# A change to a kernel

A Trainium2 kernel in raw Bass. Each change is traced through the code before it is run; then its result is given, and at the end why.

## The inputs

From the reference program:

~~~python
D_MODEL = 2048
BATCH = 1
SEQ = 512
DEPTH = 1
DEC_BATCH = 8
DEC_SEQ = 4
PAST_LEN = 2048
PAGE_SIZE = 128
D_MIX = D_MODEL
N_GROUPS = 4
D_GROUP = D_MIX // N_GROUPS
HEAD_DIM = 64
N_HEADS_FOX = D_GROUP // HEAD_DIM
N_HEADS_SB = D_GROUP // HEAD_DIM
POOL_WINDOWS = (2, 4, 8, 16)
POOL_MAX = max(POOL_WINDOWS)
POOL_CH = D_GROUP // len(POOL_WINDOWS)
CONV_W = 4
LRU_BLOCKS = 8
LRU_BLOCK_DIM = D_GROUP // LRU_BLOCKS
LRU_C = 8.0
D_FF = 4 * D_MODEL
D_IN = 9 * D_GROUP + N_HEADS_FOX
QBLOCK = 128
FORGET_BIAS = 2.0
EPS = 1e-6
kernel_name = 'hybrid_pool_rglru_fox_stickbreak_step'
~~~

The reference program's inputs, by name, type and shape:

~~~text
x_prompt: float32 [1, 512, 2048]
x_sample: float32 [8, 4, 2048]
cache_fox_kv: float32 [1, 160, 128, 2, 8, 64]
cache_fox_logf: float32 [1, 160, 128, 8]
cache_sb_kv: float32 [1, 160, 128, 2, 8, 64]
state_pool: float32 [1, 8, 15, 512]
state_conv: float32 [1, 8, 3, 512]
state_lru: float32 [1, 8, 512]
page_table: int32 [8, 16]
norm1_g: float32 [1, 2048]
w_in: float32 [1, 2048, 4616]
pool_w: float32 [1, 4, 128, 128]
pool_scale: float32 [1, 512]
conv_w: float32 [1, 4, 512]
conv_b: float32 [1, 512]
lru_wa: float32 [1, 8, 64, 64]
lru_ba: float32 [1, 512]
lru_wx: float32 [1, 8, 64, 64]
lru_bx: float32 [1, 512]
lru_lambda: float32 [1, 512]
fox_bf: float32 [1, 8]
fox_q_g: float32 [1, 64]
fox_k_g: float32 [1, 64]
out_g: float32 [1, 2048]
w_out: float32 [1, 2048, 2048]
norm2_g: float32 [1, 2048]
w_up: float32 [1, 2048, 8192]
w_down: float32 [1, 8192, 2048]
~~~

## The kernel

This version passes the check below. Parts that the changes do not touch are left out, as marked.

~~~python
from contextlib import ExitStack
import numpy as np
import concourse.bass as bass
from concourse import mybir
F32 = mybir.dt.float32
F32R = mybir.dt.float32r
I32 = mybir.dt.int32
ALU = mybir.AluOpType
ACT = mybir.ActivationFunctionType
AX_X = mybir.AxisListType.X
P = 128
D_MODEL, D_GROUP, D_FF = 2048, 512, 8192
SEQ, DEC_BATCH, DEC_SEQ = 512, 8, 4
NEW = DEC_BATCH * DEC_SEQ
# ... lines 15 to 20 left out
PAGES = PAST // PAGE
POOL_PAGES = 160
HEADS, HEAD_DIM = 8, 64
PAIRS = HEADS // 2
KEYS = PAST + NEW
KT = D_MODEL // P
GT = D_GROUP // P
ROWS = 32
POOL_MAX, CONV_W = 16, 4
LRU_C = 8.0
EPS = 1e-6
MASKED = -1.0e30
CHUNK = 2048
IN_GROUPS, OUT_GROUPS, FF_CHUNKS = 9, 4, 16
C_IN = 1
C_OUT = C_IN + 4 * IN_GROUPS
C_MLP = C_OUT + 2 * OUT_GROUPS
CHUNKS = C_MLP + 8 * FF_CHUNKS
U_POOL, X_LRU, G_LRU, FQ, FK, FV, SQ, SK, SV = range(9)
Y_POOL, Y_LRU, Y_SB, Y_FOX = U_POOL, X_LRU, SQ, FQ
V_SLOTS, X_SLOTS = 4, 6
_W = [("norm1", 16), ("norm2", 16), ("out_g", 16), ("pool_scale", 4), ("conv_w", 16), ("conv_b", 4),
      ("ba", 4), ("bx", 4), ("lam", 4), ("fox_q", 1), ("fox_k", 1), ("fox_b", 1), ("head_row", 1)]
PARAM, _at = {}, 0
for _name, _n in _W:
    PARAM[_name] = _at
# ... lines 47 to 53 stand in the diff
    _at += _n
N_CONST = _at
_D = [("fox_new", DEC_BATCH * NEW), ("sb_new", DEC_BATCH * NEW), ("own_head", D_GROUP), ("spread", P),
      ("after", P), ("same_row", P), ("query", DEC_SEQ)]
DCONST, _at = {}, 0
for _name, _n in _D:
    DCONST[_name] = _at
    _at += _n
N_DCONST = _at
def build_step(nc, xT, weights, w_early, params, consts, dconsts, pool_w, lru_w, state_pool,
               state_conv, state_lru, fox_k, fox_v, sb_k, sb_v, logf_cache, page_rows, page_ids,
               y_out, kv_out, logf_out, pool_p, conv_p, lru_p, pool_s, conv_s, lru_s, part):
    ctx = ExitStack()
    BASE = 16512
    A_CONST = BASE
    A_RAW = A_CONST + 8192 + 4096 + 2176
    A_PROJ = A_RAW + 6 * CHUNK * 4
    SLOT = GT * TOK * 4
    A_ACT = A_PROJ + IN_GROUPS * SLOT
    A_END = 229344
    def at(name, shape, dt, offset):
        return nc.alloc_sbuf_tensor_at(name, shape, dt, offset=offset)
    class Region:
        def __init__(self, start, end):
            self.next, self.end = start, end
        def take(self, name, shape, dt=F32):
            size = int(np.prod(shape[1:])) * 4
            t = at(name, shape, dt, self.next)
            self.next += (size + 31) // 32 * 32
            assert self.next <= self.end, (name, self.next, self.end)
# ... lines 84 to 89 stand in the diff
    idx = r.take("idx", [P, 8], I32)
    ids = r.take("ids", [1, DEC_BATCH * PAGES], I32)
    stat = r.take("stat", [P, 2, 4])
    dstat = r.take("dstat", [P, 24])
    top = r.take("top", [1, P])
    r.end += 4096
    decay = r.take("decay", [P, 2, PAGE * 4 + NEW])
    r = Region(A_RAW, A_PROJ)
    w_raw = [r.take(f"w_raw{i}", [P, CHUNK]) for i in range(2)]
    w_hi, w_lo = [None, None], [None, None]
    for _i in (1, 0):
        w_hi[_i] = r.take(f"w_hi{_i}", [P, CHUNK], F32R)
        w_lo[_i] = r.take(f"w_lo{_i}", [P, CHUNK], F32R)
    proj = at("proj", [P, IN_GROUPS, GT, TOK], F32, A_PROJ)
    x_act = at("x_act", [P, KT, 2 * TOK], F32R, A_ACT)
    x_in = at("x_in", [P, KT, TOK], F32, A_PROJ + 5 * SLOT)
    x_sq = at("x_sq", [P, KT, TOK], F32, A_PROJ + SLOT)
    x_rs = at("x_rs", [P, TOK], F32, A_CONST + 8192 + 4096)
    r = Region(A_PROJ + FV * SLOT, A_PROJ + (FV + 1) * SLOT)
    psum_a = r.take("psum_a", [P, POOL_MAX + SEQ])
    psum_b = r.take("psum_b", [P, POOL_MAX + SEQ])
    pseq_a = r.take("pseq_a", [P, DEC_BATCH, POOL_MAX - 1 + DEC_SEQ])
    pseq_b = r.take("pseq_b", [P, DEC_BATCH, POOL_MAX - 1 + DEC_SEQ])
    pool_w_sb = r.take("pool_w_sb", [P, GT, P])
    r = Region(A_PROJ + SQ * SLOT, A_PROJ + (SQ + 1) * SLOT)
    ext_pool = r.take("ext_pool", [P, GT, DEC_BATCH, POOL_MAX - 1 + DEC_SEQ])
    pool_d = [r.take(f"pool_d{i}", [P, TOK]) for i in range(2)]
    ext_conv = r.take("ext_conv", [P, GT, DEC_BATCH, CONV_W - 1 + DEC_SEQ])
    r = Region(A_PROJ + SK * SLOT, A_PROJ + (SK + 1) * SLOT)
    lx = r.take("lx", [P, TOK])
    lr = r.take("lr", [P, TOK])
    li = r.take("li", [P, TOK])
    la = r.take("la", [P, TOK])
    r = Region(A_PROJ + SV * SLOT, A_PROJ + (SV + 1) * SLOT)
    lm = r.take("lm", [P, TOK])
    lru_w_sb = r.take("lru_w_sb", [P, 2, GT, P])
    seq_a = r.take("seq_a", [P, DEC_BATCH, DEC_SEQ + 1])
    seq_u = r.take("seq_u", [P, DEC_BATCH, DEC_SEQ + 1])
    seq_h = r.take("seq_h", [P, DEC_BATCH, DEC_SEQ + 1])
    h0 = r.take("h0", [P, GT, DEC_BATCH])
    last_h = r.take("last_h", [P, GT])
    seq_last = r.take("seq_last", [P, GT, DEC_BATCH])
    r = Region(A_PROJ + G_LRU * SLOT, A_PROJ + (G_LRU + 1) * SLOT)
    sq_tmp = r.take("sq_tmp", [P, TOK])
    rs_tmp = r.take("rs_tmp", [P, TOK])
    y_sum = r.take("y_sum", [P, TOK])
    y_rs = r.take("y_rs", [P, TOK])
    r = Region(A_RAW, A_PROJ)
# ... lines 138 to 144 stand in the diff
    v_tok = [r.take(f"v_tok{x}", [P, GT, D_GROUP]) for x in range(2)]
    q_pad = [r.take(f"q_pad{x}", [P, DEC_BATCH, PAIRS, ROWS]) for x in range(2)]
    v_new = [r.take(f"v_new{x}", [NEW, D_GROUP]) for x in range(2)]
    k_new = [r.take(f"k_new{x}", [P, PAIRS, NEW]) for x in range(2)]
    pf = [r.take(f"pf{i}", [P, SEQ]) for i in range(2)]
    pa = [r.take(f"pa{i}", [P, SEQ]) for i in range(2)]
    r = Region(A_PROJ + G_LRU * SLOT, A_PROJ + (G_LRU + 1) * SLOT)
    wo = [r.take(f"wo{i}", [P, 2 * GT, P]) for i in range(2)]
    r = Region(A_PROJ + FV * SLOT, A_PROJ + (FV + 1) * SLOT)
    ps = [r.take(f"ps{i}", [P, SEQ]) for i in range(2)]
    ptf = r.take("ptf", [P, SEQ])
    pts = r.take("pts", [P, SEQ])
    pt_new = r.take("pt_new", [NEW, P])
    r = Region(A_PROJ + SV * SLOT, A_PROJ + (SV + 1) * SLOT)
    d_p = r.take("d_p", [P, PAGE * 4 + NEW])
    d_l = r.take("d_l", [P, PAGE * 4 + NEW])
    pt_t = r.take("pt_t", [P, 4, P])
    o_own = r.take("o_own", [P, D_GROUP])
    d_r = at("d_r", [P, PAGE * 4 + NEW], F32, A_CONST + 8192 + 4096)
    hid = at("hid", [P, 2, GT, 2 * TOK], F32R, A_PROJ)
    x_res = at("x_res", [P, KT, TOK], F32, A_PROJ + 4 * SLOT)
    r = Region(A_PROJ + 8 * SLOT, A_ACT)
    n2_tmp = [r.take(f"n2_tmp{i}", [P, TOK]) for i in range(4)]
    r = Region(A_CONST + 8192, A_RAW)
    sum_tmp = [r.take(f"sum_tmp{i}", [P, TOK]) for i in range(2)]
    bank = ctx.enter_context(nc.psum_tensor("bank", [P, 8, 512], F32))
    spare = bank[:, 6:8, 0:HALF]
    def halves(x):
        return x.rearrange("p (h t) -> p h t", h=2)
    def high_of(row):
        return halves(row[:, 0:2 * SPAN])[:, :, 0:HALF]
    def low_a(row):
        return halves(row[:, 0:2 * SPAN])[:, :, HALF:SPAN]
    def low_b(row):
        return halves(row[:, 2 * SPAN:])
    def tile_of(n):
        return 3 * (n % 2)
# ... lines 182 to 187 stand in the diff
        return par[:, PARAM[name] + k:PARAM[name] + k + 1]
    minus_one = const[0:1, N_CONST - 1:N_CONST]
    def sem(name):
        return ctx.enter_context(nc.semaphore(name))
    par_in = sem("par_in")
    consts_in = sem("consts_in")
    x_loaded = [sem(f"x_loaded{i}") for i in range(4)]
    w_loaded = [sem(f"w_loaded{i}") for i in range(2)]
    w_high = sem("w_high")
    w_low = sem("w_low")
    strips = sem("strips")
    evac = sem("evac")
    extra = sem("extra")
    added = sem("added")
    squares = sem("squares")
    summed = sem("summed")
    sums_out = sem("sums_out")
    rstd = sem("rstd")
    x_squares = sem("x_squares")
    x_folds = sem("x_folds")
    scaled = sem("scaled")
    normed = sem("normed")
    y_high = sem("y_high")
    y_low = sem("y_low")
    relu_in = sem("relu_in")
# ... lines 213 to 217 left out
    stage_end = sem("stage_end")
    small_in = sem("small_in")
    ext_ready = sem("ext_ready")
    src_out = sem("src_out")
    early_outs = sem("early_outs")
    lam_ln = sem("lam_ln")
    vecs_ready = sem("vecs_ready")
    conv_ready = sem("conv_ready")
    spare_mm = sem("spare_mm")
    spare_read = sem("spare_read")
    gates_in = sem("gates_in")
    gates_sig = sem("gates_sig")
    decay_act = sem("decay_act")
    mult_sq = sem("mult_sq")
    mult_ready = sem("mult_ready")
    mult_done = sem("mult_done")
    gelu_in = sem("gelu_in")
    gelu_arg = sem("gelu_arg")
    gelu_tanh = sem("gelu_tanh")
    lru_y = sem("lru_y")
    lru_states = sem("lru_states")
    pool_diff = sem("pool_diff")
    table_in = sem("table_in")
    signs_in = sem("signs_in")
    lf_rows = sem("lf_rows")
# ... lines 243 to 248 stand in the diff
    head_norm = sem("head_norm")
    q_scaled = sem("q_scaled")
    v_turned = sem("v_turned")
    v_stored = sem("v_stored")
    q_cleared = sem("q_cleared")
    outs = sem("outs")
    kv_stored = sem("kv_stored")
    q_padded = sem("q_padded")
    decay_in = sem("decay_in")
    decay_sum = sem("decay_sum")
    decay_carry = sem("decay_carry")
    decay_copied = sem("decay_copied")
    decay_ready = sem("decay_ready")
    f_score, s_score = sem("f_score"), sem("s_score")
    f_max = sem("f_max")
    f_exp = sem("f_exp")
    f_prob, s_prob = sem("f_prob"), sem("s_prob")
    s_ln = sem("s_ln")
    s_diff = sem("s_diff")
    f_pt, s_pt = sem("f_pt"), sem("s_pt")
    f_ptsb, s_ptsb = sem("f_ptsb"), sem("s_ptsb")
    f_av, s_av = sem("f_av"), sem("s_av")
    f_y, s_y = sem("f_y"), sem("s_y")
    y_sq = sem("y_sq")
    y_mm = sem("y_mm")
# ... lines 274 to 324 left out
    def high_part(act, c0, i=0, step=0):
# ... lines 326 to 328 left out
        nc.scalar.activation(w_hi[c0 % 2][:], w_raw[c0 % 2][:], ACT.Copy).then_inc(w_high, 1)
    def low_part(dve, c0, i=0, step=0):
        dve.wait_ge(w_high, c0 + 1 + step * i)
        nc.vector.tensor_tensor(w_lo[c0 % 2][:], w_raw[c0 % 2][:], w_hi[c0 % 2][:].bitcast(F32),
                                ALU.subtract).then_inc(w_low, 1)
    def products(base, hi, lo, row, begin, end):
        spans = [(0, 0, SPAN), (1, SPAN, SPAN), (2, 2 * SPAN, 2 * THIRD)]
        def high():
            for b, t, n in spans:
                ins = nc.tensor.matmul(bank[:, base + b, 0:n], hi, row[:, t:t + n], start=begin, stop=end)
            return ins
        def low():
            for b, t, _ in spans[:2]:
                ins = nc.tensor.matmul(bank[:, base + b, 0:HALF], lo, row[:, t:t + HALF], start=False, stop=False)
# ... lines 343 to 385 left out
    def copy_extra(act, out, n, done, rows=P):
        act.wait_ge(strips, done)
        b = tile_of(n)
        nc.scalar.activation(out[:, :, 0:EXTRA], bank[0:rows, b:b + 2, HALF:SPAN], ACT.Copy)
        nc.scalar.activation(out[:, :, EXTRA:], halves(bank[0:rows, b + 2, 0:2 * THIRD]), ACT.Copy).then_inc(extra, 1)
# ... lines 391 to 394 left out
    def low_parts(row, src, s):
        x, hi = halves(src), high_of(row).bitcast(F32)
        nc.vector.tensor_tensor(low_a(row), x[:, :, 0:EXTRA], hi[:, :, 0:EXTRA], ALU.subtract)
        nc.vector.tensor_tensor(low_b(row), x[:, :, EXTRA:], hi[:, :, EXTRA:], ALU.subtract).then_inc(s, 1)
    def gained_low(row, src, gain, s):
        x, hi = halves(src), high_of(row).bitcast(F32)
        nc.vector.scalar_tensor_tensor(out=low_a(row), in0=x[:, :, 0:EXTRA], scalar=gain, in1=hi[:, :, 0:EXTRA],
                                       op0=ALU.mult, op1=ALU.subtract)
        nc.vector.scalar_tensor_tensor(out=low_b(row), in0=x[:, :, EXTRA:], scalar=gain, in1=hi[:, :, EXTRA:],
                                       op0=ALU.mult, op1=ALU.subtract).then_inc(s, 1)
# ... lines 405 to 416 left out
    def group_norm_act(act, own, src, jobs, tmp, j0, between):
        for j, (t0, n) in enumerate(jobs):
# ... lines 419 to 425 left out
            for t in range(t0, t0 + n):
                act.wait_ge(normed, t + 1)
                nc.scalar.activation(high_of(y_row(t)), halves(tmp[t % 2][:]), ACT.Copy).then_inc(y_high, 1)
# ... lines 429 to 457 left out
    def sum_channels(pe, src, j):
        if j > 0:
            pe.wait_ge(rstd, j)
        for h in range(2):
            ins = nc.tensor.matmul(spare[:, h], ones, src[:, h * HALF:h * HALF + HALF], start=True, stop=True)
# ... lines 463 to 473 left out
    UNITS = 4 * HEADS
# ... lines 475 to 487 left out
    def _(sp):
# ... lines 489 to 504 left out
        for q in range(4):
            sp.dma_start(x_in[:, 4 * q:4 * q + 4], xT[:, 4 * q:4 * q + 4]).then_inc(x_loaded[q], 16)
            if q == 0:
                sp.dma_start(const[:], consts).then_inc(consts_in, 16)
        load_chunk(sp, 1)
        for c in range(2, C_OUT):
            load_chunk(sp, c)
            if c == 4:
# ... lines 513 to 516 left out
                sp.dma_start(ext_pool[:, :, :, 0:POOL_MAX - 1], state_pool).then_inc(small_in, 16)
# ... lines 518 to 520 left out
            if c == 12:
                sp.wait_ge(scaled, 9)
                sp.dma_start(pool_p, proj[:, U_POOL, :, SEQ - POOL_MAX + 1:SEQ]).then_inc(src_out, 16)
# ... lines 524 to 531 left out
            if c == 24:
                sp.wait_ge(new_lf, 1)
                sp.wait_ge(lf_rows, 1)
                for b in range(DEC_BATCH):
                    r0 = ROWS * (b % 4) + ROWS - HEADS
                    k0 = 4 * PAGE + DEC_SEQ * b
                    sp.dma_start(decay[r0:r0 + HEADS, b // 4, k0:k0 + DEC_SEQ],
                                 logit[:, SEQ + DEC_SEQ * b:SEQ + DEC_SEQ * b + DEC_SEQ]).then_inc(decay_in, 16)
# ... lines 540 to 546 left out
        sp.dma_start(logf_out, logit[:]).then_inc(outs, 16)
# ... lines 548 to 608 left out
    def _(pool):
        own = Own(pool, pool_own)
        pool.wait_ge(par_in, 16)
        pool.wait_ge(consts_in, 16)
        pool.dma_start(idx[:], page_rows).then_inc(lf_gather, 16)
        pool.wait_ge(lf_gather, 16)
        own.then(nc.gpsimd.tensor_scalar(idx[:], idx[:], float(HEADS), par[:, PARAM["head_row"]:PARAM["head_row"] + 1],
# ... lines 616 to 618 left out
        PRE = POOL_MAX - 1
        own.then(nc.gpsimd.memset(psum_a[:, 0:POOL_MAX], 0.0))
        own.then(nc.gpsimd.memset(psum_b[:, 0:POOL_MAX], 0.0))
# ... lines 622 to 626 left out
        for g in range(GT):
# ... lines 628 to 633 left out
            own.then(nc.gpsimd.tensor_copy(psum_a[:, POOL_MAX:], u[:, 0:SEQ]))
# ... lines 635 to 637 left out
            a, b, sa, sb_ = psum_a, psum_b, pseq_a, pseq_b
            for level in range(g + 1):
                back = 2 ** level
                own.wait()
                own.then(nc.gpsimd.tensor_tensor(b[:, POOL_MAX:], a[:, POOL_MAX:],
                                                 a[:, POOL_MAX - back:POOL_MAX + SEQ - back], ALU.add))
                lo = 2 * back - 1
                own.then(nc.gpsimd.tensor_tensor(sb_[:, :, lo:], sa[:, :, lo:], sa[:, :, lo - back:PRE + DEC_SEQ - back],
                                                 ALU.add))
                a, b, sa, sb_ = b, a, sb_, sa
            own.wait()
            own.then(nc.gpsimd.tensor_scalar(d[:, 0:SEQ], a[:, POOL_MAX:], 1.0 / w, None, ALU.mult))
            own.then(nc.gpsimd.tensor_scalar(d[:, SEQ:].rearrange("p (b t) -> p b t", b=DEC_BATCH), sa[:, :, PRE:],
                                             1.0 / w, None, ALU.mult))
            own.wait()
            own.then(nc.gpsimd.tensor_tensor(d[:, 0:POOL_MAX], a[:, POOL_MAX:2 * POOL_MAX],
                                             cc("pool_rec", g * POOL_MAX, POOL_MAX), ALU.mult))
            own.wait()
            nc.gpsimd.tensor_tensor(d[:], d[:], u, ALU.subtract).then_inc(pool_diff, 1)
        pool.wait_ge(pool_diff, GT)
        own.then(nc.gpsimd.memset(decay[:, :, 4 * PAGE:], 0.0))
        own.wait()
        for j in range(8):
            nc.gpsimd.indirect_dma_start(decay[:, j // 4, PAGE * (j % 4):PAGE * (j % 4) + PAGE], None, logf_cache,
                                         bass.IndirectOffsetOnAxis(ap=idx[:, j:j + 1], axis=0)).then_inc(lf_gather, 16)
# ... lines 663 to 668 stand in the diff
        pool.sem_inc(q_cleared, 1)
        def load_values(u):
            b, x = divmod(u, 2)
            for c in range(4):
                n = 4 * u + c
                for j in range(4):
                    page = pool.value_load(ids[0:1, PAGES * b + 4 * j + c:PAGES * b + 4 * j + c + 1], min_val=0,
                                           max_val=POOL_PAGES - 1)
                    if j == 0 and n >= V_SLOTS:
                        pool.wait_ge(d_av, n - V_SLOTS + 1)
                    pool.dma_start(v_ring[:, n % V_SLOTS, j],
                                   (fox_v, sb_v)[x][bass.ds(page, 1)].rearrange("a p n -> (a p) n")
                                   ).then_inc(v_loaded[c], 16)
        pool.wait_ge(table_in, 16)
        for u in range(2 * DEC_BATCH):
            load_values(u)
        end_stage(pool, 2)
    @block.scalar
    def _(act):
        own = Own(act, act_own)
        def f(out, in_, func, **kw):
            return nc.scalar.activation(out, in_, func, **kw)
        act.wait_ge(par_in, 16)
        high_part(act, 0)
        for t in range(KT):
            act.wait_ge(x_loaded[t // 4], 16)
            f(high_of(x_act[:, t]), halves(x_in[:, t]), ACT.Copy, scale=pcol("norm1", t)).then_inc(a_high, 1)
# ... lines 696 to 705 left out
        def forget_log():
            lf_e = rs_tmp[0:HEADS]
            act.wait_ge(scaled, 1)
            own.then(f(lf_e, logit[:], ACT.Abs, bias=par[0:HEADS, PARAM["fox_b"]:PARAM["fox_b"] + 1]))
# ... lines 710 to 738 left out
        def pool_out(g):
            act.wait_ge(src_out, 32)
            act.wait_ge(spare_mm, SPARE["pool", g] + 1)
            f(halves(proj[:, Y_POOL, g]), spare, ACT.Copy, scale=pcol("pool_scale", g)).then_inc(spare_read, 1)
        def head_square(t):
            if t == 0:
                act.wait_ge(lru_y, GT)
                act.wait_ge(scaled, 21)
            else:
                act.wait_ge(spare_mm, SPARE["head", t - 1] + 1)
            f(sq_tmp[:], proj[:, (FQ, FK)[t // 4], t % 4], ACT.Square).then_inc(head_sq, 1)
        def head_root(t):
            act.wait_ge(spare_mm, SPARE["head", t] + 1)
            if t >= 1:
                act.wait_ge(head_norm, t)
            own.then(f(halves(rs_tmp[:]), spare, ACT.Ln, scale=1.0 / HEAD_DIM, bias=EPS))
            own.wait()
            f(rs_tmp[:], rs_tmp[:], ACT.Exp, scale=-0.5).then_inc(head_rs, 1)
        def early_root(p):
            act.wait_ge(y_mm, p + 1)
            f(halves(y_rs[:]), spare, ACT.Ln, scale=1.0 / D_GROUP, bias=EPS).then_inc(y_ln, 1)
            act.wait_ge(y_ln, p + 1)
            f(y_rs[:], y_rs[:], ACT.Exp, scale=-0.5).then_inc(y_root, 1)
        for c in range(C_OUT):
            g, step = lru_step(c)
            if c + 1 < C_OUT:
                high_part(act, c + 1)
            if c == 0:
                input_squares()
            if c == 1:
# ... lines 769 to 774 stand in the diff
                gate_sigmoids(g)
            if step == 3:
                input_scale(g)
            if step == 4:
                gelu_curve(g)
            if c in POOL_AT:
                pool_out(POOL_AT[c])
            if c >= HEAD_AT:
                head_square(c - HEAD_AT)
                if c - 1 in EARLY_AT:
                    early_root(EARLY_AT.index(c - 1))
                head_root(c - HEAD_AT)
            if c == 1 + GT * G_LRU:
                act.wait_ge(new_lf, 1)
            if c == 1 + GT * SQ:
                act.wait_ge(early_outs, 2 * 16)
                act.wait_ge(conv_ready, 2 * GT)
            if c == 1 + GT * SK:
                act.wait_ge(lru_y, GT)
            if c == 1 + GT * SV:
                act.wait_ge(early_outs, 4 * 16)
            if c == 0:
                copy_extra(act, halves(logit[:]), 0, 4, HEADS)
            else:
                copy_extra(act, halves(proj[:, (c - 1) // 4, (c - 1) % 4]), c, 4 * c + 4)
            if c == 1:
                root(act, own, x_rs[:], 0, KT)
        act.wait_ge(w_high, C_OUT)
        end_stage(act, 1)
        nc.scalar.preload_act_table_set("natural_log_exp_and_others")
        def v_store(n):
            act.wait_ge(v_turned, n + 1)
            x, tt = divmod(n, 5)
            if tt < 4:
                f(v_tok[x][:, tt], bank[:, 4 + n % 4], ACT.Copy).then_inc(v_stored, 1)
            else:
# ... lines 811 to 816 stand in the diff
            act.wait_ge(s_score, i + 1)
            a = pa[i % 2][:, 0:n]
            own.then(f(a, bank[:, 1, 0:n], ACT.Abs))
            own.wait()
            own.then(f(a, a, ACT.Exp, scale=-1.0))
            own.wait()
            f(a, a, ACT.Ln, bias=1.0).then_inc(s_ln, 1)
        def prompt_exp(i):
            n = (i % 4 + 1) * P
            act.wait_ge(f_max, i + 1)
            if i >= 2:
                act.wait_ge(f_pt, i - 1)
            f(pf[i % 2][:, 0:n], bank[:, 0, 0:n], ACT.Exp, bias=stat[:, i % 2, 0:1],
              accum_out=stat[:, i % 2, 1:2]).then_inc(f_exp, 1)
        def prompt_turned(k):
            n = (k % 4 + 1) * P
            act.wait_ge(s_pt, k + 1)
            if k >= 1:
                act.wait_ge(s_av, k)
            f(pts[:, 0:n], bank[:, 2, 0:n], ACT.Copy).then_inc(s_ptsb, 1)
        def prompt_weights(i):
            n = (i % 4 + 1) * P
            act.wait_ge(s_diff, i + 1)
            if i >= 2:
                act.wait_ge(s_pt, i - 1)
            f(ps[i % 2][:, 0:n], pa[i % 2][:, 0:n], ACT.Exp).then_inc(s_prob, 1)
        def prompt_out(k):
            h, q = divmod(k, 4)
            o = HEAD_DIM * ((h + 1) % 2)
            act.wait_ge(s_av, k + 1)
            f(proj[o:o + HEAD_DIM, Y_SB, h // 2, P * q:P * q + P], bank[o:o + HEAD_DIM, 3, P:2 * P], ACT.Copy
# ... lines 848 to 866 left out
        def seq_turned(u):
# ... lines 868 to 870 left out
            own.then(f(pt_t[:], bank[:, 5].rearrange("p (j r) -> p j r", j=4), ACT.Copy))
            f(pt_new[:], bank[0:NEW, 6, 2 * P:3 * P], ACT.Copy).then_inc(d_ptsb, 1)
# ... lines 873 to 901 left out
        for t in range(KT):
# ... lines 903 to 909 left out
            f(high_of(x_act[:, t]), halves(x_res[:, t]), ACT.Copy, scale=pcol("norm2", t)).then_inc(a_high, 1)
            square_tile(act, x_res[:, t], t, n2_tmp, K_2, 0)
        def up(c0, t0, h0_, slot, k0, i=0, step=0, first=None):
            hp = step // 2
            def high(j):
                act.wait_ge(sq_in, h0_ + j + 1 + hp * i)
                f(high_of(hid[:, slot, j]), halves(n2_tmp[j % 2][:]), ACT.Copy).then_inc(hid_h, 1)
# ... lines 917 to 947 left out
    def _(dve):
# ... lines 949 to 965 left out
        def scale_rows(c):
            out = logit[:] if c == 0 else proj[:, (c - 1) // 4, (c - 1) % 4]
            dve.wait_ge(evac, 2 + c + 1)
            v.tensor_tensor(out, out, x_rs[0:HEADS] if c == 0 else x_rs[:], ALU.mult).then_inc(scaled, 1)
        PRE = CONV_W - 1
        def channel_vectors():
            own.then(v.tensor_scalar(derived[:, 0:8], par[:, PARAM["ba"]:PARAM["ba"] + 8], -1.0, None, ALU.mult))
            own.then(v.tensor_scalar(derived[:, 20:21], pcol("fox_q"), HEAD_DIM ** -0.5, None, ALU.mult))
# ... lines 974 to 981 left out
        def forget_sum():
            low = sq_tmp[0:HEADS]
            dve.wait_ge(scaled, 1)
            own.then(v.tensor_scalar(low, logit[:], par[0:HEADS, PARAM["fox_b"]:PARAM["fox_b"] + 1], 0.0,
# ... lines 986 to 988 left out
            v.tensor_tensor(logit[:], low, rs_tmp[0:HEADS], ALU.subtract).then_inc(new_lf, 1)
        def decay_sums():
            dve.wait_ge(lf_rows, 1)
            dve.wait_ge(decay_in, 16 * 8)
            for g in range(2):
                v.tensor_tensor_scan(decay[:, g], ones[:, 0:1].to_broadcast([P, 4 * PAGE + NEW]), decay[:, g], 0.0,
# ... lines 995 to 1036 left out
        def recurrence(g):
# ... lines 1038 to 1057 left out
            def row(t):
                return t[:].rearrange("p b t -> p (b t)")
            own.then(v.tensor_tensor_scan(row(seq_h), row(seq_a), row(seq_u), 0.0, ALU.mult, ALU.add))
# ... lines 1061 to 1104 left out
        for c in range(C_OUT):
# ... lines 1106 to 1121 left out
                gate_bounds(g)
            if step == 3:
                recurrence(g)
            if step == 4:
                gated_output(g)
            if c >= HEAD_AT:
                head_scale(c - HEAD_AT)
            if c in EARLY_AT:
                early_squares(EARLY_AT.index(c))
            if c - 1 in EARLY_AT:
                early_scale(EARLY_AT.index(c - 1))
            if c == 1 + GT * SK:
                dve.wait_ge(scaled, 1 + GT * SK)
                v.tensor_scalar(proj[:, SQ], proj[:, SQ], HEAD_DIM ** -0.5, None, ALU.mult).then_inc(q_scaled, 1)
            if c == 0:
                sum_tile(dve, halves(logit[:]), 0, rows=HEADS)
            else:
                sum_tile(dve, halves(proj[:, (c - 1) // 4, (c - 1) % 4]), c)
            if c == 1:
                dve.wait_ge(consts_in, 16)
                dve.wait_ge(rstd, 1)
                scale_rows(0)
            if c >= 1:
                scale_rows(c)
        dve.wait_ge(scaled, C_OUT)
# ... lines 1147 to 1154 stand in the diff
        for x in range(2):
            for h in range(2):
                o = HEAD_DIM * h
                for a in range(PAIRS):
                    src = proj[o:o + HEAD_DIM, (FQ, SQ)[x], a, SEQ:].rearrange("p (b t) -> p b t", b=DEC_BATCH)
# ... lines 1160 to 1165 stand in the diff
            dve.wait_ge(f_score, i + 1)
            v.tensor_reduce(stat[:, i % 2, 0:1], bank[:, 0, 0:n], AX_X, ALU.max, negate=True).then_inc(f_max, 1)
        def prompt_turned(k):
            n = (k % 4 + 1) * P
            dve.wait_ge(f_pt, k + 1)
            if k >= 1:
                dve.wait_ge(f_av, k)
            v.tensor_copy(ptf[:, 0:n], bank[:, 2, 0:n]).then_inc(f_ptsb, 1)
        def prompt_out(k):
            h, q = divmod(k, 4)
            o = HEAD_DIM * (h % 2)
            dve.wait_ge(f_av, k + 1)
            v.tensor_copy(proj[o:o + HEAD_DIM, Y_FOX, h // 2, P * q:P * q + P], bank[o:o + HEAD_DIM, 3, 0:P]
                          ).then_inc(f_y, 1)
        def prompt_sums(i):
            n = (i % 4 + 1) * P
            a, z = pa[i % 2][:, 0:n], bank[:, 1, 0:n]
            dve.wait_ge(s_ln, i + 1)
            own.then(v.scalar_tensor_tensor(out=a, in0=z, scalar=0.0, in1=a, op0=ALU.max, op1=ALU.add))
            own.wait()
            own.then(v.tensor_tensor_scan(pc[:, 0:n][:, ::-1], ones[:, 0:1].to_broadcast([P, n]), a[:, ::-1], 0.0,
                                          ALU.mult, ALU.add))
            own.wait()
            v.tensor_tensor(a, z, pc[:, 0:n], ALU.subtract).then_inc(s_diff, 1)
        def prompt_prob(i):
# ... lines 1191 to 1207 left out
        def seq_sums(u):
# ... lines 1209 to 1213 left out
            own.then(v.tensor_tensor_scan(d_r[:, ::-1], ones[:, 0:1].to_broadcast([P, SEQ + NEW]), d_l[:, ::-1], 0.0,
# ... lines 1215 to 1217 left out
            own.then(v.tensor_tensor(d_p[:, 0:SEQ], bank[:, 4], d_r[:, 0:SEQ], ALU.subtract))
            v.tensor_tensor(d_p[:, SEQ:], bank[:, 5, 0:NEW], d_r[:, SEQ:], ALU.subtract).then_inc(d_diff, 1)
        def seq_top(u):
            dve.wait_ge(d_stat, u // 2 + 1)
            own.then(v.tensor_reduce(top[:, 0:ROWS], bank[0:1, 4, 0:P].rearrange("p (j r) -> p r j", j=4), AX_X, ALU.max))
            own.wait()
            v.tensor_copy(top[:, ROWS:].rearrange("p (j r) -> p j r", j=3),
                          top[:, 0:ROWS].rearrange("p (j r) -> p j r", j=1).to_broadcast([1, 3, ROWS])).then_inc(d_top, 1)
# ... lines 1226 to 1349 left out
    def _(pe):
        mm = nc.tensor.matmul
        pe.wait_ge(consts_in, 16)
        def small_product(use, w, x):
# ... lines 1354 to 1361 left out
            for h in range(2):
                ins = mm(spare[:, h], w, x[:, h * HALF:h * HALF + HALF], start=True, stop=True)
# ... lines 1364 to 1372 left out
        def head_sums(t):
            pe.wait_ge(head_sq, t + 1)
            small_product(("head", t), same_head, sq_tmp)
        for c in range(C_OUT):
# ... lines 1377 to 1387 left out
                sum_channels(pe, x_sq[:, 0], 0)
            if c == DECAY_AT + 1:
                pe.wait_ge(decay_sum, 2)
                pe.wait_ge(spare_read, SPARE["x", GT - 1] + 1)
                mm(bank[:, 7, 0:2], cc("before", 0, P), decay[:, :, 4 * PAGE - 1], start=True, stop=True
                   ).then_inc(decay_carry, 1)
            if step == 0:
                decay_gate(g)
            if c in EARLY_AT:
                pe.wait_ge(y_sq, EARLY_AT.index(c) + 1)
                pe.wait_ge(head_rs, c - HEAD_AT + 1)
                for h in range(2):
                    ins = mm(spare[:, h], ones, y_sum[:, h * HALF:h * HALF + HALF], start=True, stop=True)
                ins.then_inc(y_mm, 1)
        pe.wait_ge(strips, 4 * C_OUT)
        end_stage(pe, 1)
        def turn_values(n):
            x, tt = divmod(n, 5)
            if n >= 4:
                pe.wait_ge(v_stored, n - 3)
            rows = P if tt < 4 else NEW
            for ft in range(GT):
                ins = nc.tensor.transpose(bank[0:rows, 4 + n % 4, P * ft:P * ft + P],
                                          proj[:, (FV, SV)[x], ft, P * tt:P * tt + rows], ident)
            ins.then_inc(v_turned, 1)
# ... lines 1413 to 1418 stand in the diff
        pe.wait_ge(c_ready, 1)
        pe.wait_ge(q_padded, 18)
        pe.wait_ge(decay_ready, 2)
        def scores(i):
            h, q = divmod(i, 4)
            n = P * (q + 1)
            o = [HEAD_DIM * (h % 2), HEAD_DIM * ((h + 1) % 2)]
# ... lines 1426 to 1432 stand in the diff
                rows = slice(o[x], o[x] + HEAD_DIM)
# ... lines 1434 to 1440 stand in the diff
            if x == 1:
                pe.wait_ge(f_ptsb, k + 1)
            elif k >= 1:
                pe.wait_ge(s_ptsb, k)
            src, n = (pf, ps)[x][k % 2], k % 4 + 1
            for j in range(n):
                ins = nc.tensor.transpose(bank[:, 2, P * j:P * j + P], src[:, P * j:P * j + P], ident)
            ins.then_inc((f_pt, s_pt)[x], 1)
        def weigh(k):
            h, q = divmod(k, 4)
            heads = (h, h ^ 1)
            if k >= 1:
                pe.wait_ge(f_y, k)
                pe.wait_ge(s_y, k)
            pe.wait_ge(f_ptsb, k + 1)
            pe.wait_ge(s_ptsb, k + 1)
            for j in range(q + 1):
                for x in range(2):
                    o = HEAD_DIM * (heads[x] % 2)
                    ins = mm(bank[o:o + HEAD_DIM, 3, P * x:P * x + P],
                             v_tok[x][:, j, HEAD_DIM * heads[x]:HEAD_DIM * heads[x] + HEAD_DIM],
                             (ptf, pts)[x][:, P * j:P * j + P], start=(j == 0), stop=(j == q))
                    if j == q:
                        ins.then_inc((f_av, s_av)[x], 1)
        def seq_scores(u):
# ... lines 1466 to 1473 left out
            mm(new[0:3 * ROWS], ident[:, 0:3 * ROWS], mask, start=True, stop=True)
            mm(new[3 * ROWS:], ident[:, 3 * ROWS:], mask, start=True, stop=False)
            if x == 0:
                rows = slice(ROWS * s, ROWS * s + ROWS)
                mm(new[3 * ROWS:], dc("spread", 3 * ROWS, ROWS)[rows], decay[rows, g, SEQ:], start=False, stop=False)
                mm(bank[:, 4], dc("spread", 0, P)[rows], decay[rows, g, 0:SEQ], start=True, stop=False)
            for a in range(PAIRS):
                mm(new[3 * ROWS:], q_pad[x][:, b, a], k_new[x][:, a], start=False, stop=(a == 3))
            for j in range(4):
                pe.wait_ge(k_loaded[j], 64 * (u + 1))
            for a in range(PAIRS):
                for j in range(4):
                    ins = mm(bank[ROWS * j:ROWS * j + ROWS, 4], q_pad[x][:, b, a], k_ring[:, j, :, a],
                             start=(x == 1 and a == 0), stop=(a == 3))
            ins.then_inc(d_score, 1)
        def seq_turn(u):
# ... lines 1490 to 1492 left out
            for c in range(4):
                nc.tensor.transpose(bank[:, 5, P * c:P * c + P], d_p[:, P * c:P * c + P], ident)
            nc.tensor.transpose(bank[0:NEW, 6, 2 * P:3 * P], d_p[:, SEQ:], ident).then_inc(d_pt, 1)
        def seq_shift(u):
            if u % 2 == 0:
                pe.wait_ge(d_top, u // 2 + 1)
                mm(bank[:, 4, 200:201], top[:], minus_one, start=True, stop=True).then_inc(d_shift, 1)
            else:
                pe.wait_ge(d_diff, u // 2 + 1)
                mm(bank[:, 4, 200:201], dc("after", 0, P), d_r[:, 0:1], start=True, stop=True).then_inc(d_shift, 1)
        def seq_stat(u):
            pe.wait_ge(d_max, u // 2 + 1)
            pe.wait_ge(d_prob, u + 1)
            nc.tensor.transpose(bank[0:1, 4, 0:P], dstat[:, 3:4], ident).then_inc(d_stat, 1)
        def seq_sum(u):
            pe.wait_ge(d_part, u // 2 + 1)
            mm(bank[:, 4, 202:203], dc("same_row", 0, P), dstat[:, 7:8], start=True, stop=True).then_inc(d_total, 1)
        def seq_weigh(u):
            x = u % 2
            pe.wait_ge(d_ptsb, u + 1)
            for c in range(4):
                pe.wait_ge(v_loaded[c], 64 * (u + 1))
                if c == 3:
                    mm(bank[3 * ROWS:, 6], pt_new[:, 3 * ROWS:], v_new[x][:], start=False, stop=False)
                for j in range(4):
                    ins = mm(bank[ROWS * j:ROWS * j + ROWS, 6], pt_t[:, c, ROWS * j:ROWS * j + ROWS], v_ring[:, (4 * u + c) % V_SLOTS, j],
                             start=(c == 0), stop=(c == 3))
                ins.then_inc(d_av, 1)
        def seq_combine(u):
            pe.wait_ge(d_own, u + 1)
            pe.wait_ge(d_scale, u + 1)
            for a in range(PAIRS):
                ins = mm(bank[:, 6, DEC_SEQ * a:DEC_SEQ * a + DEC_SEQ], o_own[:, P * a:P * a + P], dstat[:, 12:16],
                         start=True, stop=True)
            ins.then_inc(d_comb, 1)
        def early_product(i, part_):
# ... lines 1529 to 1533 left out
            for k in (2 * part_, 2 * part_ + 1):
                y = proj[:, EARLY[k // GT], k % GT, HALF * h:HALF * h + HALF]
                ins = mm(bank[:, 7, 0:HALF], wo[t % 2][:, k], y, start=(k == 0), stop=(k == 2 * GT - 1))
# ... lines 1537 to 1576 left out
        def mean_square():
            pe.wait_ge(summed, K_2 + KT)
            sum_channels(pe, n2_tmp[2], J_2)
        def up(c0, t0, i=0, step=0, split=None, between=None):
            for j in range(4):
                multiply_tile(pe, c0 + j, t0 + j, step * 40 // 16, i, step, split if j == 0 else None,
                              between if j == 0 else None)
        def down(c0, t0, h0_, slot, i=0, step=0):
            pe.wait_ge(hid_l, h0_ + 4 + step // 2 * i)
            for j in range(4):
                multiply_down(pe, c0 + j, t0 + 4 * j, step * 40 // 16, slot, i, step)
        up(C_MLP, T_MLP, split=KT, between=mean_square)
        with pe.Fori(0, FF_CHUNKS // 2 - 1) as i:
            up(C_MLP + 4, T_MLP + 4, i, 16)
            down(C_MLP + 8, T_MLP + 8, 0, 0, i, 16)
            up(C_MLP + 12, T_MLP + 24, i, 16)
            down(C_MLP + 16, T_MLP + 28, 4, 1, i, 16)
        up(CHUNKS - 12, T_LAST - 20)
        down(CHUNKS - 8, T_LAST - 16, 56, 0)
        down(CHUNKS - 4, T_LAST, 60, 1)
    ctx.close()
def constants():
    c = np.zeros((P, N_CONST), np.float32)
    def put(name, a):
        c[:, CONST[name]:CONST[name] + a.shape[1]] = a
    i, j = np.indices((P, P))
    put("ident", (i == j).astype(np.float32))
    put("ones", np.ones((P, P), np.float32))
    put("same_head", (i // HEAD_DIM == j // HEAD_DIM).astype(np.float32))
    put("fox_mask", np.where(j <= i, 0, MASKED).astype(np.float32))
# ... lines 1607 to 1612 stand in the diff
        d[:, DCONST[name]:DCONST[name] + a.shape[1]] = a
    row, b, k = np.indices((P, DEC_BATCH, NEW))
    query = row % DEC_SEQ
    mine = (k // DEC_SEQ == b) & (row // ROWS == 3)
    put_d("fox_new", np.where(mine & (k % DEC_SEQ <= query), 0, MASKED).astype(np.float32).reshape(P, -1))
    put_d("sb_new", np.where(mine & (k % DEC_SEQ < query), 0, MASKED).astype(np.float32).reshape(P, -1))
    row, c_ = np.indices((P, D_GROUP))
    put_d("own_head", (row % ROWS // DEC_SEQ == c_ // HEAD_DIM).astype(np.float32))
    put_d("spread", (i % ROWS == j // ROWS * HEADS + j % ROWS // DEC_SEQ).astype(np.float32))
    block, head = i % ROWS // HEADS, i % HEADS
    block_, head_ = j % ROWS // HEADS, j % HEADS
    put("before", ((i // ROWS == j // ROWS) & (head == head_) & (block < block_)).astype(np.float32))
    put_d("after", ((i % ROWS == j % ROWS) & (i // ROWS > j // ROWS)).astype(np.float32))
    put_d("same_row", (i % ROWS == j % ROWS).astype(np.float32))
    row, t = np.indices((P, DEC_SEQ))
    put_d("query", (row % DEC_SEQ == t).astype(np.float32))
    return c, d
def kernel(**inputs):
    from concourse import bacc
    from concourse.bass_utils import run_bass_kernel_spmd
    a = {k: np.asarray(v) for k, v in inputs.items()}
    def feature_major(x, lead):
        x = np.moveaxis(x, -1, 0)
        return np.ascontiguousarray(np.swapaxes(x.reshape((-1, P) + x.shape[1:]), 0, 1))
    x = np.concatenate([a["x_prompt"].reshape(SEQ, D_MODEL), a["x_sample"].reshape(NEW, D_MODEL)])
# ... lines 1638 to 1643 left out
    heads = np.concatenate([w_in[:, :n_log], w_in[:, n_log + HEADS:]], axis=1)
# ... lines 1645 to 1655 left out
    pad = np.zeros((P, 1), np.float32)
    pad[:HEADS, 0] = a["fox_bf"][0]
    head_row = (np.arange(P) % HEADS).astype(np.float32)[:, None]
# ... lines 1659 to 1664 left out
    def block_diagonal(w):
        out = np.zeros((P, GT, P), np.float32)
# ... lines 1667 to 1670 left out
    def cache(c):
        c = c[0]
        k = c[:, :, 0].reshape(-1, PAGE, PAIRS, 2, HEAD_DIM).transpose(0, 3, 4, 2, 1).reshape(-1, P, PAIRS * PAGE)
# ... lines 1674 to 1678 left out
    arrays = {
# ... lines 1680 to 1687 left out
        "page_rows": np.repeat(table.reshape(2, 4, 4, 4).transpose(1, 2, 0, 3).reshape(16, 8), HEADS, axis=0),
# ... lines 1689 to 1691 left out
    shapes = {
        "y_out": (P, KT, TOK), "kv_out": (4, P, GT, TOK), "logf_out": (HEADS, TOK),
        "pool_p": (P, GT, POOL_MAX - 1), "conv_p": (P, GT, CONV_W - 1), "lru_p": (P, GT),
        "pool_s": (P, GT, DEC_BATCH, POOL_MAX - 1), "conv_s": (P, GT, DEC_BATCH, CONV_W - 1),
# ... lines 1696 to 1707 left out
    kv = [tokens_major(got["kv_out"][i]).reshape(TOK, HEADS, HEAD_DIM) for i in range(4)]
# ... lines 1709 to 1718 left out
~~~

## The check

Each version is built for the chip and then run in the instruction-level simulator with its race detector on. The run must end, and the outputs must be finite and agree with the reference within bounds. A version can fail by a data race, a semaphore race, a deadlock, NaN or inf, wrong values, a read of memory that it has not written, or a refusal by the build. The simulator fills memory that was never written with NaN and refuses most reads of bytes that still belong to an earlier tile.

## Change 1, to the kernel above

~~~diff
--- before.py
+++ after.py
@@ -47,7 +47,7 @@
     _at += _n
 N_PARAM = _at
 _K = [("ident", P), ("ones", P), ("same_head", P), ("fox_mask", P), ("sb_mask", P),
-      ("pool_rec", GT * POOL_MAX), ("before", P), ("minus_one", 1)]
+      ("two_rows", HEADS), ("pool_rec", GT * POOL_MAX), ("before", P), ("minus_one", 1)]
 CONST, _at = {}, 0
 for _name, _n in _K:
     CONST[_name] = _at
@@ -84,6 +84,7 @@
             return t
     r = Region(A_CONST, A_CONST + 8192)
     const = r.take("const", [P, N_CONST])
+    const_r = at("const_r", [P, N_CONST], F32R, A_CONST)
     par = r.take("par", [P, N_PARAM])
     logit = r.take("logit", [HEADS, TOK])
     derived = r.take("derived", [P, 24])
@@ -138,7 +139,7 @@
     k_ring = r.take("k_ring", [P, 4, 4, PAIRS, PAGE])
     dconst = r.take("dconst", [P, N_DCONST])
     pc = r.take("pc", [P, SEQ])
-    c_prompt = r.take("c_prompt", [HEADS, SEQ])
+    c_prompt = r.take("c_prompt", [ROWS + HEADS, SEQ], F32R)
     xh = [r.take(f"xh{i}", [P, HALF]) for i in range(X_SLOTS)]
     r = Region(A_ACT, A_END)
     v_ring = r.take("v_ring", [P, V_SLOTS, 4, D_GROUP])
@@ -182,6 +183,8 @@
     def cc(name, a=0, n=1):
         return const[:, CONST[name] + a:CONST[name] + a + n]
     ident, ones, same_head = cc("ident", 0, P), cc("ones", 0, P), cc("same_head", 0, P)
+    def cr(name, a=0, n=1):
+        return const_r[:, CONST[name] + a:CONST[name] + a + n]
     def dc(name, a=0, n=1):
         return dconst[:, DCONST[name] + a:DCONST[name] + a + n]
     def pcol(name, k=0):
@@ -243,6 +246,10 @@
     lf_gather = sem("lf_gather")
     lf_ln = sem("lf_ln")
     new_lf = sem("new_lf")
+    const_round = sem("const_round")
+    c_cleared = sem("c_cleared")
+    c_sum = sem("c_sum")
+    c_high = sem("c_high")
     c_ready = sem("c_ready")
     head_sq = sem("head_sq")
     head_rs = sem("head_rs")
@@ -663,6 +670,7 @@
         pool.wait_ge(lf_gather, 16 * 9)
         pool.sem_inc(lf_rows, 1)
         end_stage(pool, 1)
+        nc.gpsimd.memset(c_prompt[:].bitcast(F32), 0.0).then_inc(c_cleared, 1)
         for x in range(2):
             own.then(nc.gpsimd.memset(q_pad[x][:], 0.0))
         own.wait()
@@ -769,6 +777,10 @@
                 softplus_lam()
             if c == 2:
                 forget_log()
+            if c == 4:
+                act.wait_ge(consts_in, 16)
+                f(cr("ident", 0, P), ident, ACT.Copy)
+                f(cr("fox_mask", 0, 2 * P + HEADS), cc("fox_mask", 0, 2 * P + HEADS), ACT.Copy).then_inc(const_round, 1)
             if step == 1:
                 gate_exps(g)
             if step == 2:
@@ -811,6 +823,10 @@
                 f(v_new[x][:], bank[0:NEW, 4 + n % 4], ACT.Copy).then_inc(v_stored, 1)
         for n in range(10):
             v_store(n)
+            if n == 4:
+                act.wait_ge(c_cleared, 1)
+                act.wait_ge(c_sum, 1)
+                f(c_prompt[0:HEADS], pc[0:HEADS], ACT.Copy).then_inc(c_high, 1)
         act.wait_ge(kv_stored, 16 * 3)
         def prompt_logs(i):
             n = (i % 4 + 1) * P
@@ -1147,8 +1163,8 @@
         dve.wait_ge(lru_states, 2 * GT)
         end_stage(dve, 1)
         dve.wait_ge(new_lf, 1)
-        v.tensor_tensor_scan(c_prompt[:], ones[0:HEADS, 0:1].to_broadcast([HEADS, SEQ]), logit[:, 0:SEQ], 0.0,
-                             ALU.mult, ALU.subtract).then_inc(c_ready, 1)
+        v.tensor_tensor_scan(pc[0:HEADS], ones[0:HEADS, 0:1].to_broadcast([HEADS, SEQ]), logit[:, 0:SEQ], 0.0,
+                             ALU.mult, ALU.subtract).then_inc(c_sum, 1)
         dve.wait_ge(head_norm, 8)
         dve.wait_ge(q_scaled, 1)
         dve.wait_ge(q_cleared, 1)
@@ -1160,6 +1176,9 @@
                     r0 = 8 * a + DEC_SEQ * h
                     v.tensor_copy(q_pad[x][o:o + HEAD_DIM, :, a, r0:r0 + DEC_SEQ], src).then_inc(q_padded, 1)
             v.tensor_copy(k_new[x][:], proj[:, (FK, SK)[x], :, SEQ:]).then_inc(q_padded, 1)
+        dve.wait_ge(c_sum, 1)
+        dve.wait_ge(c_high, 1)
+        v.tensor_tensor(c_prompt[ROWS:], pc[0:HEADS], c_prompt[0:HEADS].bitcast(F32), ALU.subtract).then_inc(c_ready, 1)
         dve.wait_ge(kv_stored, 16 * 3)
         def prompt_max(i):
             n = (i % 4 + 1) * P
@@ -1413,6 +1432,7 @@
         for n in range(10):
             turn_values(n)
         pe.wait_ge(signs_in, 16)
+        pe.wait_ge(const_round, 1)
         pe.wait_ge(v_stored, 10)
         pe.wait_ge(head_norm, 8)
         pe.wait_ge(q_scaled, 1)
@@ -1426,7 +1446,8 @@
             s = [bank[:, x, 0:n] for x in range(2)]
             if i >= 1:
                 pe.wait_ge(f_exp, i)
-            mm(s[0], ident[0:HEADS, h:h + 1].to_broadcast([HEADS, P]), c_prompt[:, 0:n], start=True, stop=False)
+            mm(s[0], cr("two_rows", h)[0:ROWS + HEADS].to_broadcast([ROWS + HEADS, P]), c_prompt[:, 0:n],
+               start=True, stop=False)
             if i >= 1:
                 pe.wait_ge(s_diff, i)
             for x in range(2):
@@ -1434,7 +1455,7 @@
                 mm(s[x], proj[rows, (FQ, SQ)[x], h // 2, P * q:P * q + P], proj[rows, (FK, SK)[x], h // 2, 0:n],
                    start=(x == 1), stop=False)
             for x in range(2):
-                mm(s[x][:, P * q:n], ident, cc(("fox_mask", "sb_mask")[x], 0, P), start=False, stop=True
+                mm(s[x][:, P * q:n], cr("ident", 0, P), cr(("fox_mask", "sb_mask")[x], 0, P), start=False, stop=True
                    ).then_inc((f_score, s_score)[x], 1)
         def turn(k, x):
             pe.wait_ge((f_prob, s_prob)[x], k + 1)
@@ -1607,6 +1628,8 @@
     put("sb_mask", np.where(j < i, 0, MASKED).astype(np.float32))
     _, g, t = np.indices((P, GT, POOL_MAX))
     put("pool_rec", (1.0 / np.minimum(2 ** (g + 1), t + 1)).astype(np.float32).reshape(P, -1))
+    row, h = np.indices((P, HEADS))
+    put("two_rows", (row % ROWS == h).astype(np.float32))
     put("minus_one", np.full((P, 1), -1, np.float32))
     d = np.zeros((P, N_DCONST), np.float32)
     def put_d(name, a):
~~~

### Trace

1. The hunks in order.
 - Constant list: `("two_rows", HEADS)` enters between `sb_mask` and `pool_rec`, so N_CONST grows by 8.
 - `const_r`: an F32R view at A_CONST, on the bytes of `const`.
 - `c_prompt`: [8, 512] F32 becomes [40, 512] F32R.
 - `cr(...)`: column slices of `const_r`.
 - Four semaphores: const_round, c_cleared, c_sum, c_high.
 - Pool: a memset of `c_prompt` after stage 1.
 - ACT at c == 4: in-place copies of ident and of 264 columns from `fox_mask`.
 - ACT after `v_store(4)`: `pc[0:8]` copied to `c_prompt[0:8]`.
 - DVE: the scan now writes `pc[0:8]` and increments c_sum; a new subtract writes `c_prompt[32:40]` and increments c_ready.
 - PE: a wait on const_round; the first product of `scores` and the mask products take F32R operands.
 - Host: `two_rows` values.

2. Constant layout. ident is at 0, ones 128, same_head 256, fox_mask 384, sb_mask 512, two_rows 640 to 647, pool_rec 648, before 712, minus_one 840; N_CONST = 841. `cc("fox_mask", 0, 2 * P + HEADS)` covers 384 to 647: both masks and two_rows, stopping just before pool_rec. `minus_one = const[0:1, N_CONST - 1:N_CONST]` is column 840, still the last entry.

3. Does the 8192-byte region still hold? const is 3364, padded to 3392; par 88 columns, 352; logit 544 columns, 2176; derived 96; idx 32; ids 512; stat 32; dstat 96; top 512. The total is 7200. decay adds 2 * 544 * 4 = 4352, giving 11552 against 12288. `d_r` and `x_rs` start at 12288, so nothing collides.

4. The A_RAW region: c_prompt still takes 512 * 4 = 2048 bytes per partition; only its partition count grows. Offsets: k_ring 32768, dconst 5664, pc at 38432, c_prompt at 40480 to 42528. No later tile moves.

5. What lay under pc and c_prompt? w_raw takes 0 to 16384, w_hi[1] and w_lo[1] reach 32768, w_hi[0] 40960, w_lo[0] 49152. Chunk 36, the last of stage 1, uses slot 0, so PE reads these bytes late. PE does `pe.wait_ge(strips, 4 * C_OUT)` before `end_stage(pe, 1)`; Pool's memset follows `end_stage(pool, 1)` and DVE's scan follows `end_stage(dve, 1)`. The body of end_stage is left out. DVE also waits `scaled` at C_OUT, and the last scaling follows `evac`, hence the last products. On Pool, the neighbouring memset of q_pad already overwrites x_act bytes that PE reads in stage 1, so the printed stage order has to cover PE there as well. No printed line breaks it.

6. Rounding constants in place: can the ACT write meet a reader? ACT waits `consts_in` at 16 first, so DMA has written the bytes. In stage 1 the printed readers use `ones`, `same_head`, `before` and pool_rec: columns outside 0 to 127 and 384 to 647. Some PE lines of stage 1 are left out and cannot be judged.

7. `turn_values` reads `ident` before `pe.wait_ge(const_round, 1)`. Is that a race with the c == 4 copy? The first copy has no increment. ACT next issues further `high_part` calls, each incrementing w_high, and waits `act.wait_ge(w_high, C_OUT)` before `end_stage(act, 1)`. The Trainium skill's PSUM page calls the ScalarE queue strict FIFO, and an attached increment fires on completion, so w_high = 37 comes after both copies. Weight products of the late chunks need w_high in any case, and PE has waited for all strips before transposing. The order holds without const_round. Both ident values, 0 and 1, survive rounding, so F32 readers later see the same matrix.

8. The chain for c_prompt. Pool memset covers 40 partitions, c_cleared = 1. DVE scan writes pc[0:8], c_sum = 1. ACT waits both, writes c_prompt[0:8], c_high = 1. DVE waits c_sum and c_high, writes c_prompt[32:40], c_ready = 1. PE waits c_ready. The memset precedes both later writes through c_cleared and c_high; the DVE read of its own scan is guarded by `dve.wait_ge(c_sum, 1)`, which a same-engine read needs. Rows 8 to 31 hold zero, written before PE's read. Each semaphore has one increment, so no wait can be met by another one.

9. Could the ACT wait after `v_store(4)` close a cycle? PE's turn_values(8) needs v_stored 5, already given by v_store(4); turn_values(9) needs 6 and may pause. ACT waits only on the memset, first on Pool after stage 1, and on the scan, which needs `new_lf` from stage 1. Neither depends on v_stored. DVE then waits head_norm, q_scaled, q_cleared before c_high; q_cleared comes from Pool alone. PE's wait on c_ready follows. No cycle.

10. Does pc get overwritten early? `prompt_sums` first writes pc on DVE after `s_ln`, well behind the DVE wait on c_high, by which the ACT read of pc is finished. DVE's own subtract reads pc before it in program order, and c_ready leads through scores and s_ln back to that write.

11. Operand legality. The subtract has two SBUF inputs, both from partition 0, so the quadrant hazard in the Trainium skill's VectorE page does not arise; its output starts at 32. The matmul contracts 40 partitions from 0 on both sides, both F32R, output 128 partitions and n of 128 to 512 columns in one bank. Mask products also have both operands F32R. Writers into F32R names are ACT Copy and the DVE subtract; the exception is `memset(c_prompt[:].bitcast(F32), 0.0)`, an F32 write of zero, which is the same in either format. Whether the builder objects to an unrounded producer in an F32R tile is not printed, and the Trainium skill does not say.

12. Values. two_rows is `row % ROWS == h`: for h = 3, rows 3, 35, 67, 99; within 0:40 that is 3 and 35. `cr("two_rows", h)[0:ROWS + HEADS]` is column 640 + h, so the product is c_prompt[3] + c_prompt[35] = high + (pc - high), about the full cumulative sum. The rounded -1e30 stays finite and still vanishes under exp. i = 0: bank 0 columns 0:128 start with the broadcast, then the F32 score, then the mask; i = 3 has n = 512 and mask columns 384:512; i = 31 has h = 7, rows 7 and 39. Bank 1 still starts at `start=(x == 1)`. Accumulation is in fp32 whatever the input format.

13. Host names: `row, h = np.indices((P, HEADS))` leaves `i, j` alone; `row` is reassigned before its later uses. No stale name follows.

14. Weighing. No fault was found on the printed lines. The riskiest access is PE's F32R read of c_prompt rows 0 to 39, closed by `pe.wait_ge(c_ready, 1)` behind the c_cleared, c_high chain. What remains is a possible builder objection to the F32 memset under an F32R tile, and the unseen PE lines of stage 1. The forecast is a pass.

Verdict before the run: it passes the check (chance of passing: 82 in 100).

### Result

The version read memory that it had not written, or went out of bounds.

~~~text
RuntimeError: Attempt to read data for sbuf tensor const_49 (id: 6) accessed memory that's potentially conflicting with
  - const_r_50 (line 75, 
~~~

## Trying a fix

The message reports a read through `const_49` on bytes that conflict with `const_r_50`; it is cut after line 75, so the reading instruction is not named. `const_r` lies at A_CONST on the bytes of `const`. At c == 4 ACT writes columns 0 to 127 and 384 to 647 through `cr`, which hands them to `const_r`. The printed `ident` still names `const`, and `turn_values` transposes with it afterwards, most likely the refused read. The alias and its in-place copies set this off. Every F32 reader of `ident` needs the new owner's name, including `turn`, `seq_scores`, `seq_turn` and `seq_stat`. One definition through `cr`, viewed as F32, mends all; only the rounding copy must read `const`. A separate 1568-byte tile would not fit the 736 bytes left in the constant area.

~~~diff
--- before.py
+++ after.py
@@ -183,7 +183,7 @@
     def cc(name, a=0, n=1):
         return const[:, CONST[name] + a:CONST[name] + a + n]
-    ident, ones, same_head = cc("ident", 0, P), cc("ones", 0, P), cc("same_head", 0, P)
     def cr(name, a=0, n=1):
         return const_r[:, CONST[name] + a:CONST[name] + a + n]
+    ident, ones, same_head = cr("ident", 0, P).bitcast(F32), cc("ones", 0, P), cc("same_head", 0, P)
     def dc(name, a=0, n=1):
         return dconst[:, DCONST[name] + a:DCONST[name] + a + n]
@@ -780,5 +780,5 @@
             if c == 4:
                 act.wait_ge(consts_in, 16)
-                f(cr("ident", 0, P), ident, ACT.Copy)
+                f(cr("ident", 0, P), cc("ident", 0, P), ACT.Copy)
                 f(cr("fox_mask", 0, 2 * P + HEADS), cc("fox_mask", 0, 2 * P + HEADS), ACT.Copy).then_inc(const_round, 1)
             if step == 1:
~~~

After the rounding copies, all printed reads of the identity and both masks go through `const_r`; untouched columns stay with `const`. The F32 view keeps transpose formats and values, and the stage end already orders ACT's copy before `turn_values`. No space or semaphore count changes. The risks are a left-out reader of `ident` before the copy, ownership tracked more coarsely than columns, or a second fault behind the first. A pass is more likely than not. Chance of passing: 76 in 100.

The patched version failed with a data race.

~~~text
PsumBankConflict: PSUM bank conflict (core 0): PE WRITE(bank) and the earlier PE WRITE(bank) both use PSUM bank 0, partitions 0-31, and nothing orders them: the earlier instruction is PE instruction #3252 and engine PE is only synchronized with PE instructions through #3221. PSUM collision: two Tensor Engine matmuls from different row tiles (stationary operands at SBUF partitions 0 and 64, tiling mode 64x128) write the same PSUM bank quadrant (partitions 0-127 and 0-127) without ordering. The PE array runs different row tiles of one tiling mode concurrently; on trn2 this is NRT error 1004 (PSUM_COLLISION) at 4 or more fp32 columns per matmul and silently wrong sums at 1-2 columns. Order the two with a semaphore wait, or put them on different banks. (neuron-cc's scheduler fences such pairs, in a pass concourse does not run; Tile serializes the accesses to each PSUM bank.)
[cut]
~~~

### A second try, on top of the first

The first fault is gone: the run got past the refused read, and another one that it hid now shows. PE writes bank 0 from stationary operands at partitions 0 and 64, both in mode 64x128, with nothing that orders #3252 and its successor; the tail is cut. In `scores`, the change widened the broadcast product from 8 to 40 rows, which need a 64-row tile at partition 0. For odd h, first at i = 4, `o[0]` is 64, so the F32 score product uses the other 64-row tile on the same bank. The 8-row product had another mode. A repair can separate these tiles, or order the two products with a wait or an explicit drain. Contracting all 128 partitions spans both, as the mask products do. `c_prompt` gains 88 zero rows from the existing memset, and DVE's residual must stay on rows 32 to 39. Bank 1 receives no broadcast, so only this product needs mending.

~~~diff
--- before.py
+++ after.py
@@ -140,5 +140,5 @@
     dconst = r.take("dconst", [P, N_DCONST])
     pc = r.take("pc", [P, SEQ])
-    c_prompt = r.take("c_prompt", [ROWS + HEADS, SEQ], F32R)
+    c_prompt = r.take("c_prompt", [P, SEQ], F32R)
     xh = [r.take(f"xh{i}", [P, HALF]) for i in range(X_SLOTS)]
     r = Region(A_ACT, A_END)
@@ -1179,5 +1179,6 @@
         dve.wait_ge(c_sum, 1)
         dve.wait_ge(c_high, 1)
-        v.tensor_tensor(c_prompt[ROWS:], pc[0:HEADS], c_prompt[0:HEADS].bitcast(F32), ALU.subtract).then_inc(c_ready, 1)
+        v.tensor_tensor(c_prompt[ROWS:ROWS + HEADS], pc[0:HEADS], c_prompt[0:HEADS].bitcast(F32),
+                        ALU.subtract).then_inc(c_ready, 1)
         dve.wait_ge(kv_stored, 16 * 3)
         def prompt_max(i):
@@ -1447,5 +1448,5 @@
             if i >= 1:
                 pe.wait_ge(f_exp, i)
-            mm(s[0], cr("two_rows", h)[0:ROWS + HEADS].to_broadcast([ROWS + HEADS, P]), c_prompt[:, 0:n],
+            mm(s[0], cr("two_rows", h).to_broadcast([P, P]), c_prompt[:, 0:n],
                start=True, stop=False)
             if i >= 1:
~~~

The broadcast now uses all 128 rows, so it no longer shares the 64x128 mode with the score product behind it. `two_rows` also selects rows 64 + h and 96 + h, but the memset leaves both zero, so the sum is unchanged. `c_prompt` keeps 2048 bytes per partition and no semaphore count moves. What remains is the chance of a later fault or a numerical bound; a pass is likely. Chance of passing: 84 in 100.

The patched version passed the check.

The run confirms that both faults are gone; it was not run on a chip. The row-tile patch cures the collision: the broadcast contracts all 128 rows, giving up the 40-row operand and any concurrency with the score product's tile. The first patch changes no access, only the name that `ident` reads under, and the program kept the alias, whose one objector was the check. No hunk was tested alone.

## Why change 1 failed

The deciding rule for the alias comes from the check's text and the first message: bytes last written under one tensor's name may, for most reads, not be read under another's. Before the change `const` was the one tensor on those bytes.

On the printed lines only the checker objects to this alias: ident holds 0 and 1, taken here to survive rounding, and on ScalarE's FIFO queue the copies precede the last of the `w_high` increments that `act.wait_ge(w_high, C_OUT)` counts. That PE starts `turn_values` only after that wait rests on `end_stage`, whose body is left out, and so does the first try's sentence on the stage end. Not run on a chip.

The second fault rests on another rule, from the second message and the Trainium skill's PSUM page: two products from different row tiles of one tiling mode may run concurrently, and queue order does not keep their writes to one bank and quadrant apart. Before the change the 8-row broadcast needed a 32-row tile, another mode than the 64-row score product, so the pair could not meet. That fault is one of the chip itself.

The trace in hindsight. Step 7 met the place of the first fault and closed it on the wrong question. It proved the order of copy and transposes and ended with "F32 readers later see the same matrix". That settles values and timing, not ownership: it was assumed that a read through `const` stays allowed once `const_r` has written the bytes. Step 1 had already recorded that the view lies on the bytes of `const`, and step 6 sorted columns by timing only.

Step 11 met the place of the second fault. It noted "The matmul contracts 40 partitions from 0 on both sides" and checked formats and the bank's width, but did not set this product beside the next one on the same bank, whose operands start at `o[0]`. Taking i = 4, where h = 1, would have shown it. Step 12 walked i = 0, 3 and 31 for values; i = 31 has odd h too, so the pair of tiles was within reach.

The sums in steps 2 to 5 recount correctly: N_CONST 841, 7200, 11552, 38432. Step 14 inherits both gaps: it ranked the read of `c_prompt` as the riskiest access. Its doubt about the F32 memset did not come true, since the patched version passed with that memset in place.

To carry over. When a change lays a second named tensor over a live one and writes through it, list every later read, under the old name, of bytes last written through it: this simulator refuses most such reads even where the order holds and the values are unchanged. When it changes which rows a product contracts, or how many, compare its row tile and mode with those of the products near it that write the same PSUM bank and quadrant with no wait or drain between that covers the earlier product.
